# A change to a kernel

A Trainium2 kernel in raw Bass. Each change is traced through the code before it is run; then its result is given, and at the end why.

## The inputs

From the reference program:

~~~python
D_MODEL = 1024
BATCH = 1
SEQ = 512
DEPTH = 1
HEAD_DIM = 64
H_NSA = 4
H_DIL = 6
H_SB = 6
DIL_PAIRS = ((128, 1), (512, 4), (2048, 16))
N_DIL_GROUPS = len(DIL_PAIRS)
H_PER_DIL = H_DIL // N_DIL_GROUPS
CMP_LEN = 32
CMP_STRIDE = 16
CMP_HIDDEN = 128
SEL_BLOCK = 64
SEL_TOPK = 16
WIN_NSA = 512
Q_BLOCK = 128
D_FF = 4 * D_MODEL
N_SOFTMAX_HEADS = H_NSA + H_DIL
RMS_EPS = 1e-6
NEG_INF = -1e30
FORCE_BONUS = 1e4
NSA_Q_W = H_NSA * HEAD_DIM
NSA_KV_W = 6 * HEAD_DIM
NSA_GATE_W = 3 * H_NSA
DIL_W = 3 * H_DIL * HEAD_DIM
SB_W = 3 * H_SB * HEAD_DIM
D_PROJ = NSA_Q_W + NSA_KV_W + NSA_GATE_W + DIL_W + SB_W
PROJ_SPLITS = (NSA_Q_W, NSA_Q_W + NSA_KV_W, NSA_Q_W + NSA_KV_W + NSA_GATE_W,
               NSA_Q_W + NSA_KV_W + NSA_GATE_W + DIL_W)
D_CAT = (H_NSA + H_PER_DIL + H_SB) * HEAD_DIM
DEPTH_2 = 2
CHUNK = 64
N_MIXERS = 2
RWKV_HEAD = 64
RWKV_HEADS = D_MODEL // RWKV_HEAD
DECAY_LORA = 64
AAA_LORA = 64
MV_LORA = 32
GATE_LORA = 160
GN_EPS = 64e-5
CONV_WIDTH = 31
def setup_inputs(seed=0):
    out = dict(first_inputs(seed))
    for name, value in second_inputs(seed + 1).items():
        if name != "x":
            out[name + "_2"] = value
    return out
def setup_inputs(seed=0):
    import zlib
    import numpy as np
    out = dict(_drawn_inputs(seed))
    spreads = {}
    factors = {'norm_mix': 3.493,
     'qk_gain_nsa': 8.0,
     'qk_gain_dil': 8.0,
     'cmp_pe': 2.995,
     'mem_norm_g_2': 8.0,
     'norm_xattn_g_2': 8.0,
     'rwkv_w1_2': 3.434,
     'rwkv_w2_2': 3.43,
     'rwkv_ln_g_2': 3.316,
     'rwkv_ln_b_2': 8.0,
     'conv_b_in_2': 7.59,
     'conv_dw_b_2': 4.285,
     'conv_ln_g_2': 2.875,
     'conv_ln_b_2': 8.0,
     'conv_b_out_2': 5.16}
    for name, (base, spread) in spreads.items():
        noise = np.random.default_rng([zlib.crc32(name.encode()), seed]).standard_normal(out[name].shape)
        drawn = base * np.exp(spread * noise) if base else spread * noise
        out[name] = jnp.asarray(drawn.astype(out[name].dtype))
    for name, factor in factors.items():
        out[name] = (out[name] * factor).astype(out[name].dtype)
    return out
~~~

## The kernel

This version passes the check below. Parts that the changes do not touch are left out, as marked.

~~~python
from contextlib import ExitStack
import numpy as np
import concourse.bass as bass
from concourse import mybir
F32 = mybir.dt.float32
F32R = mybir.dt.float32r
ACT = mybir.ActivationFunctionType
ALU = mybir.AluOpType
AX = mybir.AxisListType
P = 128
T = 512
D = 1024
KD = D // P
HD = 64
NB = T // P
MEM = 256
RING = 4
# ... lines 18 to 22 left out
T_Q, T_CMP, T_KSEL, T_KWIN, T_V, T_DQ, T_DK, T_DV, T_SQ, T_SK, T_SV = 0, 2, 3, 4, 5, 6, 9, 12, 15, 18, 21
N_PROJ = 24
# ... lines 25 to 56 left out
    def __init__(self, nc, name):
        self.sem = nc.alloc_semaphore(name)
        self.base = 0
# ... lines 60 to 62 left out
    def __init__(self, signal):
        self.sem, self.base = signal.sem, signal.base
# ... lines 65 to 67 left out
    def __init__(self, k, start):
        self.k, self.at = k, start
    def tile(self, name, *shape, dtype=F32):
        self.k.tiles += 1
        t = self.k.nc.alloc_sbuf_tensor_at(f"{name}_{self.k.tiles}", [P, *shape], dtype, offset=self.at)
        self.at += 4 * int(np.prod(shape))
        return t
# ... lines 75 to 77 left out
    def __init__(self, nc):
        self.nc = nc
        self.signals, self.spare = {}, []
        self.tiles = 0
        self.chunk = 0
        self.first = self.limit = 0
    def tile(self, name, shape, dtype):
        self.tiles += 1
        return self.nc.sbuf_tensor(f"{name}_{self.tiles}", shape, dtype)
# ... lines 87 to 105 left out
    def vec(self, name, i):
        c = VEC[name] + i
        return self.vecs[:, c:c + 1]
# ... lines 109 to 114 left out
    def __init__(self, stack, k, name, *shape):
        self.hi = stack.enter_context(k.tile(f"{name}_hi", [P, *shape], F32R))
        self.lo = stack.enter_context(k.tile(f"{name}_lo", [P, *shape], F32R))
class Halves:
    def __init__(self, hi, lo):
        self.hi, self.lo = hi, lo
# ... lines 121 to 124 left out
    def __init__(self, k, a, hs, st):
        self.k, self.a, self.hs = k, a, hs
        self.sq_at = -(-k.nc.sbuf_base // 32) * 32
        self.hs_at, self.xg_at = self.sq_at - 2 * 4 * KD * T, self.sq_at + 2 * 4 * T
        self.sq, self.xg = st.enter_context(k.tile("sq0", [P, 2, T], F32)), st.enter_context(k.tile("xg0", [P, 2, T], F32))
        assert k.nc.sbuf_base == self.xg_at + 2 * 4 * T
        self.landed = [k.marks(f"x{m}_landed") for m in range(KD)]
        self.vecs, self.consts, self.made = k.marks("vecs_landed", "consts_landed", "made")
        self.marks = k.marks("squared", "squares_added", "ahead_hi", "ahead_lo")
        self.free, self.used, self.hi, self.lo = k.sig("bank_free", "chunk_used", "weights_hi", "weights_lo")
        self.hi, self.lo = k.marks("weights_hi", "weights_lo")
        self.slots = k.slots()
        self.handed = self.marks[3]
        k.advance(KD, "squared", "squares_added", "ahead_hi", "ahead_lo")
        k.advance(16, "vecs_landed", "consts_landed", *(f"x{m}_landed" for m in range(KD)))
        k.advance(2 + len(self.EPS), "made")
        k.advance(RING, "chunk_used")
        k.bias = {value: k.eps[:, n:n + 1] for n, value in enumerate(self.EPS)}
# ... lines 143 to 159 left out
            act.activation(self.hs.hi[:, m, :], k.x[:, m, :], ACT.Copy, scale=k.vec("norm_mix", m)).then_inc(hi.sem, 1)
# ... lines 161 to 181 left out
            v.scalar_tensor_tensor(self.hs.lo[:, m, :], k.x[:, m, :], k.vec("norm_mix", m), as_float(self.hs.hi[:, m, :]),
                                   ALU.mult, ALU.subtract).then_inc(lo.sem, 1)
# ... lines 184 to 226 left out
class Linear:
    def __init__(self, k, m_tiles, kt, src, act=None, vector=None, pool=None, width=T, feed=None, unroll=False,
# ... lines 229 to 231 left out
        self.width, self.feed, self.norm, self.bank, self.ready, self.unroll = width, feed, norm, bank, ready, unroll
# ... lines 233 to 259 left out
        used, free, hi_r, lo_r, fed = self.marks
# ... lines 261 to 279 left out
        used, free, hi_r, lo_r, fed = self.marks
        summed, root, inverse, added = self.norm_marks
# ... lines 282 to 367 left out
        used, free, hi_r, lo_r, fed = self.marks
# ... lines 369 to 374 left out
        used, free, hi_r, lo_r, fed = self.marks
# ... lines 376 to 381 left out
        used, through = self.marks[0], self.through(m)
# ... lines 383 to 400 left out
        used, free, hi_r, lo_r, fed = self.marks
        summed, root, inverse, added = self.norm_marks
# ... lines 403 to 427 left out
        used, free, hi_r, lo_r, fed = self.marks
# ... lines 429 to 445 left out
    def vector(self, e):
        k = self.k
        summed, root, inverse, added = self.norm_marks
        if self.feed is not None:
            self.feed.vector(e)
        if self.norm:
            e.wait_ge(root.sem, root(1))
            e.reciprocal(k.root[:, :], k.root[:, :]).then_inc(inverse.sem, 1)
# ... lines 454 to 486 left out
def copy_out(k, out, scale=1.0, width=T):
    used, free = k.marks("chunk_used", "bank_free")
    def act(e, i, j):
        e.wait_ge(used.sem, used(i * 4 + (j + 1)))
        e.activation(dyn(out, i * 4 + j)[:, 0:width], k.ps[:, j, 0:width], ACT.Copy, scale=scale).then_inc(free.sem, 1)
    return act
class ClosingTile:
    SIDES = (slice(0, T // 2), slice(T // 2, T))
    BLOCKS = ((0, 1), (2, 3))
    def __init__(self, k, last):
        self.k, self.last = k, last
        self.closing = k.marks("side_product", "side_added", "side_squared", "side_summed", "side_root", "side_inverse", "side_spread")
        k.advance(1, "side_product")
        k.advance(2, "side_added", "side_squared", "side_summed", "side_root", "side_inverse", "side_spread")
        assert last.held == 1 and last.m_tiles == KD and last.bank == 0 and KD * last.kt % 8 == 0
# ... lines 502 to 522 left out
        product, added, squared, summed, root, inverse, spread = self.closing
# ... lines 524 to 529 left out
        k, (product, added, squared, summed, root, inverse, spread) = self.k, self.closing
# ... lines 531 to 534 left out
    def tile(self, pe):
        k, last = self.k, self.last
        pe.wait_ge(last.evicted.sem, last.evicted(KD - 4 + RING))
        self.side(pe, 0, {})
        pe.wait_ge(last.added.sem, last.added(KD - 1))
        for b in range(4):
            pe.matmul(k.ps[:, 4 + b, 0:1], k.squares[:, b * P:(b + 1) * P], k.ones[:, 0:1], start=True, stop=False)
        pe.wait_ge(last.evicted.sem, last.evicted(KD - 1 + RING))
        self.side(pe, 1, {4: lambda pe: self.sums(pe, 0), 8: lambda pe: self.spreads(pe, 0)})
        self.sums(pe, 1)
        self.spreads(pe, 1)
    def squares(self, act):
        k, (product, added, squared, summed, root, inverse, spread) = self.k, self.closing
# ... lines 548 to 554 left out
    def evict(self, v, h):
# ... lines 556 to 562 left out
        v.tensor_tensor(x, x, self.k.ps[:, 3 - h, self.SIDES[h]], ALU.add).then_inc(added.sem, 1)
# ... lines 564 to 566 left out
    def inverted(self, v, h):
        k, root, inverse = self.k, self.closing[4], self.closing[5]
        v.wait_ge(root.sem, root(h + 1))
        v.reciprocal(k.root[:, 8 + 2 * h:10 + 2 * h], k.root[:, 2 * h:2 * h + 2]).then_inc(inverse.sem, 1)
# ... lines 571 to 573 left out
class Scratch:
    def __init__(self, squared, more=None):
        self.slots = [t[:, n, :] for t in (squared, more) if t is not None for n in range(2)]
        self.squared = squared
def residual(k, kt, src, tmp, per=1, bias=None, squares=True, gain=None, feed=None, early=None, bank=0, ready=None, prev=None,
             packed=False, fill=None, closing=False, interleaved=0, successor=None, joined=False):
    used, free, sq, ac = k.marks("chunk_used", "bank_free", "squared", "squares_added")
# ... lines 581 to 586 left out
    def vector(e, i, j):
# ... lines 588 to 594 left out
        if bias is None:
            ins = e.tensor_tensor(k.x[:, m, :], k.x[:, m, :], k.ps[:, bank + j, :], ALU.add)
        else:
            ins = e.scalar_tensor_tensor(k.x[:, m, :], k.x[:, m, :], k.vec(bias, m), k.ps[:, bank + j, :], ALU.add, ALU.add)
        ins.then_inc(free.sem, 1)
# ... lines 600 to 621 left out
    def act(e, i, j):
# ... lines 623 to 628 left out
        if gain is not None:
            e.activation(ahead.hi[:, m, :], k.x[:, m, :], ACT.Copy, scale=k.vec(gain, m)).then_inc(hi_r.sem, 1)
# ... lines 631 to 633 left out
    def pool(e, i, j):
# ... lines 635 to 640 left out
        else:
            e.wait_ge(ac.sem, ac(m))
            e.tensor_tensor(k.squares[:, :], k.squares[:, :], slots[m % depth], ALU.add).then_inc(ac.sem, 1)
# ... lines 644 to 655 left out
class Heads:
    TILES = [(T_Q, 0), (T_KSEL, 2), (T_KWIN, 3), (T_Q + 1, 0), (T_DQ, 4), (T_DK, 5), (T_DQ + 1, 4), (T_DK + 1, 5),
# ... lines 658 to 663 left out
    def __init__(self, k, a, pj, start, kc, vc, top, pr_at):
        self.k, self.a, self.pj, self.pr, self.vt, self.kc, self.vc = k, a, pj, pj.pr, pj.vt, kc, vc
# ... lines 666 to 686 left out
        pr, vt = self.pr, self.vt
# ... lines 688 to 690 left out
    def wait(self, e, name, n):
        e.wait_ge(self.s[name].sem, self.s[name](n))
    def done(self, ins, name, n=1):
        ins.then_inc(self.s[name].sem, n)
# ... lines 695 to 708 left out
        elif n in (7, 8):
            self.pj.wait(v, "z_ready", 16)
        v.wait_ge(self.pj.free.sem, self.pj.free(t + 1 + RING))
        at = self.pr[:, self.TILES[n][0], :].rearrange("p (b t) -> p b t", b=NB)
        self.done(v.tensor_tensor(self.sq[n], at, at, ALU.mult), "heads_squared")
    def raws(self, v):
        self.wait(v, "cmp_small", 48)
        v.wait_ge(self.pj.free.sem, self.pj.free(self.pj.TILES.index(T_CMP) + 1 + RING))
        kv = self.pr[:, T_CMP, :].rearrange("p (n j) -> p j n", j=16)
# ... lines 718 to 742 left out
    def root(self, act):
        k = self.k
        self.wait(act, "heads_summed", len(self.TILES))
# ... lines 746 to 819 left out
    def normed(self, v, t):
        tile, gain = self.TILES[t]
        self.wait(v, "heads_spread", t + 1)
        self.done(v.scalar_tensor_tensor(self.pr[:, tile, :], self.pr[:, tile, :], self.k.vec("gains", gain),
                                         self.k.ps[:, t % 2, :], ALU.mult, ALU.mult), "heads_normed")
# ... lines 825 to 830 left out
    def turn(self, pe, i):
# ... lines 832 to 837 left out
        for b in range(NB):
            mm = pe.transpose(self.k.ps[:, b0, b * P:(b + 1) * P], self.pr[:, V_TILES[i], b * P:(b + 1) * P], self.k.ident)
        self.done(mm, "values_turned")
    def turned(self, v, i):
        self.wait(v, "values_turned", i + 1)
        self.done(v.tensor_copy(self.vt[:, :, i, :], self.k.ps[:, 5 + i % 3, :].rearrange("p (b d) -> p b d", b=NB)),
                  "values_turned_out")
class Projection:
    H = 6
# ... lines 847 to 868 stand in the diff
            k.advance(count, *names)
    def linear(self, hs, ready):
        return Linear(self.k, N_PROJ, KD, hs, act=self.in_scalar, vector=self.in_vector, pool=self.in_pool,
                      fill=self.in_tensor, unroll=True, norm=True, ready=ready, middle=self.amid)
    def wait(self, e, name, n):
        e.wait_ge(self.s[name].sem, self.s[name](n))
    def done(self, ins, name, n=1):
        ins.then_inc(self.s[name].sem, n)
    def step(self, t):
        return divmod(t - self.FIRST, 3)
# ... lines 879 to 887 stand in the diff
        if h >= 0 and part == 0:
            if h:
                self.values(pe, h - 1)
            if h == self.H - 1:
                self.heads.turn_hidden(pe)
            for u in self.order(h):
                self.z(pe, u)
# ... lines 895 to 900 stand in the diff
            self.heads.compress(pe)
        elif t == N_PROJ - 3:
            self.heads.compressed(pe)
# ... lines 904 to 906 left out
            self.heads.spread(pe, q + 2)
            if q == 5:
                self.heads.key_sum(pe)
# ... lines 910 to 925 stand in the diff
        if h >= 0 and part == 0:
            if h:
                self.rounded(act, h - 1)
            if h == self.H - 1:
                self.heads.hidden_turned(act)
            self.absolutes(act, h)
        elif h >= 0 and part == 1:
            self.logarithms(act, h)
        elif h >= 0:
            self.softplus_rounded(act, h)
            if t == N_PROJ - 4:
# ... lines 937 to 942 stand in the diff
            self.heads.rounded(act)
        elif t == N_PROJ - 3:
            self.heads.key_squares(act)
            self.heads.key_root(act)
    def in_vector(self, v, i, j):
# ... lines 948 to 951 left out
        if t == N_PROJ - 3:
            self.heads.rests(v)
        elif t == N_PROJ - 2:
# ... lines 955 to 970 stand in the diff
            self.rest(v, h - 1)
        elif h >= 0 and part == 1:
            if t != N_PROJ - 2:
# ... lines 974 to 1002 left out
    def turn(self, pe, i):
        pe.wait_ge(self.free.sem, self.free(i + 1 + RING))
        for b in range(NB):
            mm = pe.transpose(self.k.ps[:, 5 + i, b * P:(b + 1) * P], self.pr[:, T_SV + i, b * P:(b + 1) * P], self.k.ident)
        self.done(mm, "transposed")
    def turned(self, act, i):
# ... lines 1009 to 1026 stand in the diff
        return t[:, c:c + w]
    def order(self, h):
        return [4 * h + i for i in ((0, 1, 2, 3) if h == 0 else (1, 2, 3, 0))]
    def place(self, u):
        return 4 * (u // 4) + self.order(u // 4).index(u)
    def bank(self, u):
        return 4 + u % 4
    def z(self, pe, u):
        h, kb = self.sticks[u]
        o, w = 64 * (h % 2), T - kb * P
        if h:
# ... lines 1038 to 1046 stand in the diff
        self.done(pe.matmul(self.k.ps[:, self.bank(u), 0:w], self.pr[o:o + 64, T_SK + h // 2, kb * P:(kb + 1) * P],
                            self.pr[o:o + 64, T_SQ + h // 2, kb * P:T], start=True, stop=False, skip_group_check=True),
                  "z_ready")
    def accumulate(self, pe, u):
# ... lines 1051 to 1057 left out
        for later in range(kb + 1, 4):
            for n, part in enumerate((self.parts.hi, self.parts.lo)):
                mm = pe.matmul(k.ps[:, self.bank(u), (later - kb) * P:T - kb * P], self.negs[:, 1, :],
                               self.cut(part, 4 * h + 3 - later, T - later * P), start=False, stop=(later == 3 and n == 1),
                               skip_group_check=True)
        self.done(mm, "log_weights")
    def values(self, pe, h):
        o = 64 * (h % 2)
        self.wait(pe, "weights_ready", 4 * h + 4)
        for kb in range(4):
            mm = pe.matmul(self.k.ps[o:o + 64, 4, kb * P:T], self.vt[:, kb, 4 + h // 2, o:o + 64],
                           self.cut(self.at, 4 * h + 3 - kb, T - kb * P), start=(kb == 0), stop=(kb == 3),
                           skip_group_check=True)
# ... lines 1071 to 1133 left out
class Softmax:
    NM, L, W, E, NMM, EL = range(6)
    def __init__(self, k, a, pj, heads, start):
        self.k, self.pj, self.heads = k, pj, heads
        self.pr, self.vt, self.cat, self.gates, self.kc, self.vc = pj.pr, pj.vt, pj.cat, pj.gates, heads.kc, heads.vc
        units = []
        for pair in range(2):
            for b, key in ((0, None), (1, T_KSEL), (2, T_KWIN)):
                for half in range(2):
                    units.append((T_Q + pair, half, key, (0, 64 * (b == 2)), 0, SLOPES[6 + 2 * pair + half]))
        for g in range(3):
            for j in range(2):
                units.append((T_DQ + g, j, T_DK + g, (1 + g, 64 * j), 1 + g, SLOPES[2 * g + j]))
        self.units, self.U = units, len(units)
        free = Arena(k, start.hs_at)
        heads.far = free.tile("dist", CST["fan"] - N_KEEP)
        self.dist = heads.far[:, 0:2048].rearrange("p (a t) -> p a t", a=4)
        self.dist_cmp = heads.far[:, 2048:2048 + 128].rearrange("p (a t) -> p a t", a=4)
        self.p_even, self.p_cmp, self.st = free.tile("sm_p", self.U - 4, T - P), free.tile("sm_pc", 2, 4, 32), free.tile("sm_st", 2, 6, 32)
        assert free.at <= start.hs_at + 2 * 4 * KD * T
        self.fourth = pj.sp[:, 0:T].rearrange("p (b t) -> p b t", b=NB)
        self.part = Linear(k, KD, 3, Halves(pj.cat.hi[:, 3:6, :], pj.cat.lo[:, 3:6, :]), packed=True, unroll=True)
# ... lines 1156 to 1175 left out
        bank, c = (0, 1, 2, 3, 0, 1)[u // 8 * 2 + u % 2], u % 8 // 2 * P
# ... lines 1177 to 1179 left out
    def tensor(self, pe):
        k, pr, vt, kc, vc, units = self.k, self.pr, self.vt, self.kc, self.vc, self.units
# ... lines 1182 to 1278 left out
    def vector(self, v):
        k, cat, gates, dist, dist_cmp, units = self.k, self.cat, self.gates, self.dist, self.dist_cmp, self.units
# ... lines 1281 to 1298 left out
        def weigh(n):
# ... lines 1300 to 1304 left out
            v.reciprocal(el[:, 0:12], l[:, 0:12]).then_inc(sm.sem, 1)
# ... lines 1306 to 1308 left out
            v.tensor_tensor(w[:, 0:12], el[:, 0:12], gates[:, n, :], ALU.mult).then_inc(wt.sem, 1)
# ... lines 1310 to 1312 left out
            v.reciprocal(nmm[:, 4:6], nmm[:, 2:4]).then_inc(sm.sem, 1)
# ... lines 1314 to 1320 left out
        def scale(n, some):
# ... lines 1322 to 1324 left out
        def taken(qb, n):
            m = 2 * qb + n
            part.wait_summed(v, m)
            v.tensor_tensor(k.x[:, m, :], k.x[:, m, :], k.ps[:, self.added_bank(qb, n), :], ALU.add).then_inc(added.sem, 1)
        def sums(qb, i):
            v.wait_ge(oh.sem, oh(3 * qb + i + 1))
            v.tensor_tensor(cat.lo[:, i, qb * P:(qb + 1) * P], k.ps[:, 6 + (3 * qb + i) % 2, 0:P],
                            as_float(cat.hi[:, i, qb * P:(qb + 1) * P]), ALU.subtract).then_inc(oe.sem, 1)
# ... lines 1333 to 1366 left out
    def scalar(self, act):
        k, cat, units, U, part, probs = self.k, self.cat, self.units, self.U, self.part, self.probs
        stats, width, pt, NM, L, E = self.stats, self.width, self.pt, self.NM, self.L, self.E
        NMM = self.NMM
# ... lines 1371 to 1377 left out
        def merged(qb):
            act.wait_ge(sm.sem, sm(5 * qb + 1))
            for j in range(2):
                act.activation(stats(qb, E)[:, j:6:2], stats(qb, NM)[:, 12 + j:18:2], ACT.Exp,
                               scale=-1.0, bias=stats(qb, NMM)[:, j:j + 1]).then_inc(mg.sem, 1)
# ... lines 1383 to 1435 left out
def first_block(k, a):
    nc = k.nc
    with ExitStack() as outer:
        tile = lambda st, name, *shape: st.enter_context(k.tile(name, [P, *shape], F32))
        top = nc.sbuf_usable_end // 64 * 64 - 4 * 12 * T
        cat = Arena(k, top).split("cat", 6, T)
        with ExitStack() as mixers:
            pr_at = -(-nc.sbuf_base // 32) * 32
            pr = tile(mixers, "proj", N_PROJ, T)
            assert nc.sbuf_base == pr_at + 4 * N_PROJ * T
            gates = tile(mixers, "gates", NB, 12)
            kc = tile(mixers, "kc", 32)
            vc = tile(mixers, "vc", 64)
            vt = tile(mixers, "values", NB, 7, P)
# ... lines 1450 to 1456 stand in the diff
                run(k, start, linear, projection, softmax)
                softmax.close()
                k.retire(*(f"x{m}_landed" for m in range(KD)), *Heads.NAMES)
        low = k.low
        k.retire("z_ready", "softplus_steps", "softplus_log",
                 "softplus_raw", "softplus_ready", "log_weights", "weights_raw", "weights_ready", "sb_out", "sb_out_taken",
                 "sb_out_hi", "gate_sums", "gates_made", "gates_masked", "biased", "weights", "small_steps")
# ... lines 1464 to 1483 left out
        used, free, whole_r, hi, lo = k.marks("chunk_used", "bank_free", "hidden_whole", "hidden_hi", "hidden_lo")
        def act(e, i, j, free=free, hi=hi):
# ... lines 1486 to 1499 left out
        stages.append(Linear(k, half, KD, k.ahead, act=act, vector=vector, norm=(n == 0), bank=4, prev=KD,
                             ready=ready if n == 0 else None))
# ... lines 1502 to 1507 left out
class Feed:
    def __init__(self, rec, i, whole, before=None):
        self.k, self.rec, self.i, self.whole, self.before = rec.k, rec, i, whole, before
        self.n = whole.shape[1]
        self.marks = rec.k.marks("mix_based", "mix_made", "fed_hi", "fed")
        self.handed = self.marks[3]
        rec.k.advance(KD, "mix_based", "mix_made", "fed_hi", "fed")
    def base(self, act, m):
# ... lines 1516 to 1520 left out
        act.activation(self.whole[:, m % self.n, :], rec.h[:, m, :], ACT.Copy, scale=rec.keep(self.i, m)).then_inc(based.sem, 1)
# ... lines 1522 to 1538 left out
class MixInputs:
    PARTS = ((1, 5, 0), (4, 6, 64), (5, 7, 192), (5, 4, 320))
    def __init__(self, rec, feed, last_square):
        k = rec.k
        self.k, self.rec, self.feed, self.last_square = k, rec, feed, last_square
        self.marks = k.marks("summed", "root", "inverse", "squares_added")
        self.squared, self.root_spread = k.marks("squared", "side_spread")
        k.advance(1, "summed", "root", "inverse", "side_spread")
# ... lines 1547 to 1552 left out
        summed, root, inverse, added = self.marks
# ... lines 1554 to 1574 left out
    def scalar(self, act):
        k, rec = self.k, self.rec
        summed, root, inverse, added = self.marks
        act.wait_ge(summed.sem, summed(1))
        act.activation(k.root[:, 0:NB], k.ps[:, 4:4 + NB, 0], ACT.Sqrt, scale=1.0 / D, bias=k.bias[1e-6]).then_inc(root.sem, 1)
# ... lines 1580 to 1599 left out
    def vector(self, v):
        k, rec = self.k, self.rec
        summed, root, inverse, added = self.marks
        v.wait_ge(root.sem, root(1))
        v.reciprocal(k.root[:, 8:8 + NB], k.root[:, 0:NB]).then_inc(inverse.sem, 1)
        rec.done(v.memset(rec.inner_w[64:65, :], 1.0), "constant_made")
        v.wait_ge(self.root_spread.sem, self.root_spread(1))
        def normed(m):
            rec.done(v.scalar_tensor_tensor(rec.h[:, m, :], k.x[:, m, :], k.vec("mix0", m), k.ps[:, 0, :], ALU.mult, ALU.mult),
                     "h_made")
# ... lines 1610 to 1631 left out
class Recurrence:
# ... lines 1633 to 1635 left out
    def __init__(self, k, a, low):
        self.k, self.a, self.low = k, a, low
        at = lambda kb: Arena(k, low + 1024 * kb)
# ... lines 1639 to 1647 left out
        self.gate, self.gate_rest = at(84).tile("gate", T), at(86).tile("gate_rest", T)
# ... lines 1649 to 1656 left out
        s.at = rates.at
# ... lines 1658 to 1670 left out
        self.W, self.Q, self.S = late.tile("W", NB, 2, 64), late.tile("Q", NB, 2, 64), late.tile("S", self.C, 64)
# ... lines 1672 to 1685 left out
    def wait(self, e, name, n):
        e.wait_ge(self.m[name].sem, self.m[name](n))
    def done(self, ins, name, n=1):
        ins.then_inc(self.m[name].sem, n)
# ... lines 1690 to 1721 left out
        used, self.free = k.marks("chunk_used", "bank_free")
# ... lines 1723 to 1763 left out
        k, wait, done = self.k, self.wait, self.done
# ... lines 1765 to 1784 left out
    def keys_scalar(self, act, i, j):
        k, wait, done = self.k, self.wait, self.done
# ... lines 1787 to 1792 left out
        act.activation(self.sq[:, t % 2, :], k.ps[:, j, :], ACT.Square, scale=k.vec("k_k", t)).then_inc(self.k_free.sem, 1)
# ... lines 1794 to 1851 left out
    def grow(self, act, p):
        k, wait, done = self.k, self.wait, self.done
        wait(act, "cumulated", p + 1)
        if p >= 2:
            wait(act, "vec", 4 * p - 4)
# ... lines 1857 to 1861 left out
        k, wait, done = self.k, self.wait, self.done
# ... lines 1863 to 1875 left out
        wait, done = self.wait, self.done
# ... lines 1877 to 1880 left out
        wait, done = self.wait, self.done
# ... lines 1882 to 1902 left out
        k, wait, done = self.k, self.wait, self.done
# ... lines 1904 to 1916 left out
        wait, done = self.wait, self.done
# ... lines 1918 to 1921 left out
        done(v.tensor_tensor(cut(K_), cut(K_), Em[:, :, 1:self.L + 1], ALU.mult), "vec")
        wait(v, "key_normed", p + 1)
        done(v.tensor_tensor(B_, A_, B_, ALU.mult), "vec")
        wait(v, "vec", 4 * p + 2)
        done(v.scalar_tensor_tensor(cut(A_), cut(A_), -1.0, E[:, :, 0:self.L], ALU.mult, ALU.mult), "vec")
        done(v.tensor_tensor(cut(B_), cut(B_), Em[:, :, 1:self.L + 1], ALU.mult), "vec")
# ... lines 1928 to 1946 left out
        k, wait = self.k, self.wait
# ... lines 1948 to 1960 left out
        at = slice(8 * (p % 4), 8 * (p % 4) + 8)
# ... lines 1962 to 1971 left out
        k, wait, done = self.k, self.wait, self.done
# ... lines 1973 to 1988 left out
    def solve_steps(self, v, batch):
        wait, done = self.wait, self.done
# ... lines 1991 to 2001 left out
        for s in range(31):
            rows, cols = 31 - s, s + 1
# ... lines 2004 to 2019 left out
        wait, done = self.wait, self.done
# ... lines 2021 to 2026 left out
        at = slice(8 * (p % 4), 8 * (p % 4) + 8)
# ... lines 2028 to 2034 left out
        k, wait, done = self.k, self.wait, self.done
# ... lines 2036 to 2047 left out
        k, wait, done = self.k, self.wait, self.done
# ... lines 2049 to 2052 left out
        for at, n in enumerate((2, 3, 0, 1)):
# ... lines 2054 to 2066 left out
        k, wait, done = self.k, self.wait, self.done
# ... lines 2068 to 2085 left out
        k, wait, done = self.k, self.wait, self.done
# ... lines 2087 to 2092 left out
        k, wait, done = self.k, self.wait, self.done
# ... lines 2094 to 2107 left out
        k, wait, done = self.k, self.wait, self.done
# ... lines 2109 to 2118 left out
        k, wait, done = self.k, self.wait, self.done
# ... lines 2120 to 2127 left out
        k, wait, done = self.k, self.wait, self.done
# ... lines 2129 to 2140 left out
        k, wait, done = self.k, self.wait, self.done
# ... lines 2142 to 2152 left out
        k, wait = self.k, self.wait
# ... lines 2154 to 2167 left out
        k, wait, done = self.k, self.wait, self.done
# ... lines 2169 to 2182 left out
        k, wait, done = self.k, self.wait, self.done
# ... lines 2184 to 2192 left out
        k, wait, done = self.k, self.wait, self.done
# ... lines 2194 to 2205 left out
        k, wait, done = self.k, self.wait, self.done
# ... lines 2207 to 2214 left out
        k, wait, done = self.k, self.wait, self.done
# ... lines 2216 to 2221 left out
        k, wait, done = self.k, self.wait, self.done
# ... lines 2223 to 2226 left out
        wait, done = self.wait, self.done
# ... lines 2228 to 2232 left out
        k, wait, done = self.k, self.wait, self.done
# ... lines 2234 to 2239 left out
        k, wait, done = self.k, self.wait, self.done
# ... lines 2241 to 2400 left out
    def __init__(self, k, a, low, done_with):
        self.k, self.a, self.used = k, a, done_with
        at = lambda kb: Arena(k, low + 1024 * kb)
        self.mem, self.sq = at(48).tile("mem", KD, MEM), at(40).tile("sqm", KD, MEM)
        self.root, self.bank = k.root[:, 0:MEM], k.ps[:, 5, 0:MEM]
        self.loaded, self.squared, self.added, self.summed, self.rooted, self.inverted = k.marks(
            "memory_loaded", "memory_squared", "memory_added", "memory_summed", "memory_root", "memory_inverse")
        k.advance(16, "memory_loaded")
        k.advance(KD, "memory_squared")
        k.advance(KD - 1, "memory_added")
        k.advance(1, "memory_summed", "memory_root", "memory_inverse")
# ... lines 2412 to 2432 left out
class GroupNorm:
    def __init__(self, k, a, recurrence, z, ms, room, late):
        self.k, self.a, self.z, self.ms = k, a, z, ms
        self.mem, self.memory_root = recurrence.memory.mem, recurrence.memory.root
        self.y, self.bonus, self.inner, self.inner_rest = recurrence.RA[:, 0], recurrence.vv, recurrence.inner_g, recurrence.inner_rest
        self.picks, self.rows = recurrence.spread, recurrence.rows
        self.gw_lo = Arena(k, room.at).tile("gate_w_lo", D, dtype=F32R)
        self.wb = room.tile("gwb", 2, D)
        self.gw_hi, self.gw_rest = late.tile("gate_w_hi", D, dtype=F32R), late.tile("gate_w_rest", D, dtype=F32R)
        self.sqt, self.rtt = room.tile("gsq", 2, T), room.tile("grt", T)
        self.marks = k.marks("gn_mean", "gn_centred", "gn_squared", "gn_summed", "gn_root", "gn_inverse", "gn_spread",
                             "lora_out", "gn_scaled", "gn_shifted", "gn_done", "z_hi", "z_lo")
        self.gains = k.marks("gn_w_rounded", "gn_w_lo", "gn_rounded", "gn_rest")
        k.advance(2, "gn_w_rounded", "gn_w_lo")
        k.advance(1, "gn_rounded", "gn_rest")
        self.memory = k.marks("normed", "fed_hi", "fed")
        self.loaded, self.inverted = k.marks("lora_loaded"), recurrence.memory.inverted
        self.splits = k.marks("weights_hi", "weights_lo")
        self.handed, self.fed = self.marks[12], self.memory[2]
        self.slots = k.slots()
        k.advance(KD, "gn_mean", "gn_centred", "gn_squared", "gn_summed", "gn_spread", "lora_out", "gn_scaled", "gn_shifted",
                  "gn_done", "z_hi", "z_lo", "normed", "fed_hi", "fed")
        k.advance(1, "gn_root", "gn_inverse")
        k.advance(16, "lora_loaded")
# ... lines 2457 to 2466 left out
    def gate(self, pe, m):
        k, nd, go, lo = self.k, self.marks[10], self.marks[7], self.gains[1]
        if m == 0:
            pe.wait_ge(lo.sem, lo(2))
        if m >= 3:
            pe.wait_ge(nd.sem, nd(m - 2))
        out, w = k.ps[:, 5 + m % 3, :], slice(m * P, (m + 1) * P)
        pe.matmul(out, self.gw_hi[:, w], self.inner.hi[:, :], start=True, stop=False)
        pe.matmul(out, self.gw_hi[:, w], self.inner.lo[:, :], start=False, stop=False)
        pe.matmul(out, self.gw_lo[:, w], self.inner.hi[:, :], start=False, stop=False)
        pe.matmul(out, self.gw_rest[:, w], self.inner_rest[:, :], start=False, stop=True).then_inc(go.sem, 1)
# ... lines 2478 to 2505 left out
    def scalar(self, act):
        k, y, ld = self.k, self.y, self.loaded
        me, ce, sq, va, rt, iv, sp_r, go, n1, n2, nd, zh, zl = self.marks
        normed, hi, fed = self.memory
# ... lines 2510 to 2548 left out
    def vector(self, v):
# ... lines 2550 to 2552 left out
        normed, hi, fed = self.memory
# ... lines 2554 to 2594 left out
class MemoryKeys:
    def __init__(self, k, km, vt, turned):
        self.k, self.km, self.vt, self.raw = k, km, vt, turned
        self.used, self.free, self.tr, self.te = k.marks("chunk_used", "bank_free", "transposed", "transposed_out")
        k.advance(4, "transposed", "transposed_out")
# ... lines 2600 to 2623 left out
class Attention:
    U = 16
    def __init__(self, k, km, vt, at):
        self.k, self.km, self.vt = k, km, vt
        self.q, small = at(0).tile("q", KD, T), at(16)
        self.p, self.st, self.pt = small.tile("xp", 4, MEM), small.tile("xst", 3, 16), at(80).tile("xpt", 2, 2, T)
        self.out = Halves(at(0).tile("os_hi", KD, T, dtype=F32R), at(64).tile("os_lo", KD, T, dtype=F32R))
        self.marks = k.marks("scores", "maxima", "exps", "sums_inverted", "scaled", "transposed", "transposed_out",
                             "pv_done", "mixer_out_hi", "mixer_out")
        self.handed = self.marks[9]
        k.advance(self.U, "scores", "maxima", "exps", "sums_inverted", "scaled")
        k.advance(self.U // 2, "transposed", "transposed_out", "pv_done", "mixer_out_hi", "mixer_out")
# ... lines 2636 to 2691 left out
    def vector_step(self, v, t):
        k, st = self.k, self.st
# ... lines 2694 to 2707 left out
    def scalar_step(self, act, t):
        k, st = self.k, self.st
        sc, mx, ex, rc, wt, tr, te, po, oh, oe = self.marks
        for u in self.units(t):
# ... lines 2712 to 2714 left out
            act.activation(self.p[:, u % 4, :], k.ps[:, u % 2, 0:MEM], ACT.Exp, bias=st[:, 0, u:u + 1],
                           accum_out=st[:, 1, u:u + 1]).then_inc(ex.sem, 1)
# ... lines 2717 to 2741 left out
class Conformer:
    PAIR_OPS = 2 * (TAPS - PE_TAPS)
    BOUNDS = (0, 0, 11, 31, 44, 64, 88, 108, 128)
    def __init__(self, k, at, top, ready, prev):
# ... lines 2746 to 2796 left out
    def inputs_vector(self, v, i, j):
# ... lines 2798 to 2809 left out
        v.scalar_tensor_tensor(u[:, f, TAPS - 1:], k.ps[:, 4 + j - 1, :], k.vec("cb_in", f), sg[:, f % 2, :],
                               ALU.add, ALU.mult).then_inc(self.free.sem, 2)
# ... lines 2812 to 2863 left out
    def diagonal(self, act, m):
# ... lines 2865 to 2868 left out
        for out, part in ((self.diag_hi[m % 2], as_float(self.taps_hi)), (self.diag_lo[m % 2], self.taps_lo)):
            for t in range(PE_TAPS):
                act.activation(out[:, t, :], self.k.ident, ACT.Copy, scale=part[:, m, t:t + 1]).then_inc(self.dg.sem, 1)
# ... lines 2872 to 2896 left out
    def memory_vector(self, v, i, j):
# ... lines 2898 to 2903 left out
        for m in range(KD):
            v.scalar_tensor_tensor(y[:, m, :], k.ps[:, 0, :], -1.0 / D, y[:, m, :], ALU.mult, ALU.add).then_inc(ce.sem, 1)
        v.wait_ge(rt.sem, rt(1))
        v.reciprocal(k.ps[:, 2, :], self.rt[:, :]).then_inc(iv.sem, 1)
# ... lines 2908 to 2919 left out
    def memory_scalar(self, act, i, j):
# ... lines 2921 to 2929 left out
        if m == 14:
            act.wait_ge(va.sem, va(1))
            act.activation(self.rt[:, :], k.ps[:, 1, :], ACT.Sqrt, scale=1.0 / D, bias=k.bias[1e-5]).then_inc(rt.sem, 1)
        if m == 15:
            for n in range(KD):
                act.wait_ge(n1.sem, n1(n + 1))
                act.activation(y[:, n, :], y[:, n, :], ACT.Silu, bias=k.vec("cln_b", n)).then_inc(n2.sem, 1)
# ... lines 2937 to 2999 left out
class FinalNorm(ClosingTile):
    def __init__(self, k, last, out):
        super().__init__(k, last)
        self.out = out
        self.stored = k.marks("final_normed", "stored")
# ... lines 3005 to 3008 left out
    def vector(self, v):
        k, normed = self.k, self.stored[0]
        def scaled(h, t):
            v.scalar_tensor_tensor(k.x[:, t, self.SIDES[h]], k.x[:, t, self.SIDES[h]], k.vec("final", t), k.ps[:, h, 0:T // 2],
                                   ALU.mult, ALU.mult).then_inc(normed.sem, 1)
# ... lines 3014 to 3027 left out
    def sync(self, sp):
        normed, stored = self.stored
        for h in range(2):
            for m in range(KD):
                sp.wait_ge(normed.sem, normed(KD * h + m + 1))
# ... lines 3033 to 3036 left out
def second_block(k, a, recurrence, result):
# ... lines 3038 to 3048 left out
    ms, km, vt = at(32).split("ms", KD, MEM), at(48).tile("km", KD, MEM), at(56).tile("vt", 2, D)
# ... lines 3050 to 3059 left out
    kv = Linear(k, 2 * KD, KD, ms, act=keys_scalar, width=MEM, ready=gn.fed, fill=gn.fill, unroll=True)
    out = residual(k, KD, z, tmp, gain="xattn0", ready=gn.handed, prev=0, fill=keys.turn, early=keys.turned)
    stages = [gn, kv, out]
    for layer in range(2):
# ... lines 3064 to 3073 left out
        kv = conformer.memory(again, ms)
# ... lines 3075 to 3105 left out
def chunks(w):
    K, M = w.shape
    per = -(-K // 1024)
    full = np.zeros((per * 1024, M), w.dtype)
    full[:K] = w
    return np.ascontiguousarray(full.reshape(per, 8, P, M // P, P).transpose(3, 0, 2, 1, 4)).reshape(-1, P, 1024)
def stream(w, early=0):
    K, M = w.shape
# ... lines 3114 to 3117 left out
    tiles = tiles.reshape(-1, 8, P, P)
    return np.ascontiguousarray(tiles.transpose(0, 2, 1, 3)).reshape(-1, P, 1024)
def interleave(w, pairs):
    K = w.shape[0]
    return w.reshape(K, 2, pairs, P).transpose(0, 2, 1, 3).reshape(K, -1)
def layout(i):
    c = lambda *s: np.arange(*s)
# ... lines 3125 to 3131 stand in the diff
    ffn = lambda l: [chunks(fw(l)[:, :2 * cut]), stream(n["ffn_w_out_2"][l][:cut], FFN_PARTS[0] - 4), chunks(fw(l)[:, 2 * cut:]),
                     stream(n["ffn_w_out_2"][l][cut:], FFN_PARTS[1] - 4)]
    wall = np.concatenate([chunks(w) if w.ndim == 2 else w for w in [
        w_in[:, cols.reshape(-1, P)[Projection.TILES].reshape(-1)], stream(n["w_out"][0][384:]), stream(n["w_out"][0][:384]),
# ... lines 3136 to 3156 left out
    lora_a = np.concatenate([w1, a1, a1, g1[:, :P], *[g1[:, P:]] * 4], axis=1)
    lora_b = np.zeros((4, P, D), lora_a.dtype)
    lora_b[0, :64], lora_b[1, :64], lora_b[1, 64:] = n["rwkv_w2_2"][0], n["rwkv_a2_2"][0], n["rwkv_a2_2"][0]
    lora_b[0, 64] = n["rwkv_w0_2"][0]
    lora_b[2], lora_b[3, :96] = n["rwkv_g2_2"][0][:P], np.concatenate([n["rwkv_g2_2"][0][P:]] * 3)
    w2 = n["cmp_w2"][0]
    return {
# ... lines 3164 to 3170 stand in the diff
        "lora_a": np.ascontiguousarray(lora_a.reshape(KD, P, 448).transpose(1, 0, 2)),
        "lora_b": np.ascontiguousarray(lora_b.transpose(1, 0, 2)),
    }
# ... lines 3174 to 3216 left out
~~~

## The check

Each version is built for the chip and then run in the instruction-level simulator with its race detector on. The run must end, and the outputs must be finite and agree with the reference within bounds. A version can fail by a data race, a semaphore race, a deadlock, NaN or inf, wrong values, a read of memory that it has not written, or a refusal by the build. The simulator fills memory that was never written with NaN and refuses most reads of bytes that still belong to an earlier tile.

## Change 1, to the kernel above

~~~diff
--- before.py
+++ after.py
@@ -847,22 +847,23 @@
     FIRST = 6
     START = (0, 128, 384, 768)
     HEADS = 9
+    TURN_GATES = 14
     TILES = [T_SV, T_SV + 1, T_SV + 2, T_SQ, T_SK, T_SQ + 1, T_SK + 1, T_SQ + 2, T_SK + 2] + \
         [t for t, _ in Heads.TILES] + [T_CMP, T_V, T_DV, T_DV + 1, T_DV + 2]
-    def __init__(self, k, a, st, pr, vt, gates, cat, hs, pieces):
-        self.k, self.a, self.pr, self.vt, self.gates, self.cat, self.h = k, a, pr, vt, gates, cat, pieces
+    def __init__(self, k, a, st, pr, vt, gates, cat):
+        self.k, self.a, self.pr, self.vt, self.gates, self.cat = k, a, pr, vt, gates, cat
         self.sticks = [(h, kb) for h in range(self.H) for kb in (3, 2, 1, 0)]
         tile = lambda name, *shape: st.enter_context(k.tile(name, [P, *shape], F32))
-        self.sp, self.at, self.gw, self.valid = tile("sb_sp", 1280), tile("sb_at", 1280), tile("gates_w", KD, 12), \
-            tile("valid", 1)
+        self.sp, self.at, self.valid = tile("sb_sp", 1280), tile("sb_at", 1280), tile("valid", 1)
         self.parts, self.negs = Split(st, k, "sb_parts", 1280), st.enter_context(k.tile("negs", [P, 2, P], F32R))
         self.used, self.free, self.inverse = k.marks("chunk_used", "bank_free", "inverse")
+        self.raw_gates = pr[0:12, T_DV, :]
         self.s = {n: k.marks(n) for n in (
-            "gate_w_loaded", "normed", "gate_sums", "gates_made", "gates_masked", "transposed", "transposed_out",
+            "valid_loaded", "gate_sums", "gates_made", "gates_masked", "transposed", "transposed_out",
             "z_ready", "softplus_steps", "softplus_log", "softplus_raw", "softplus_ready", "softplus_hi", "softplus_lo",
             "log_weights", "weights_raw", "weights_ready", "negs_made", "sb_out", "sb_out_taken", "sb_out_hi")}
         n = len(self.sticks)
-        for names, count in ((("gate_w_loaded",), 32), (("normed", "gate_sums"), KD), (("gates_made", "gates_masked"), 1),
+        for names, count in ((("valid_loaded",), 16), (("gate_sums", "gates_masked"), 1), (("gates_made",), 3),
                              (("transposed", "transposed_out"), 3), (("negs_made",), 2),
                              (("z_ready", "softplus_log", "softplus_raw", "softplus_ready", "softplus_hi", "softplus_lo", "log_weights",
                                "weights_raw", "weights_ready"), n), (("softplus_steps",), 2 * n), (("sb_out", "sb_out_taken", "sb_out_hi"), self.H)):
@@ -879,9 +880,6 @@
     def in_tensor(self, pe, t):
         if 2 <= t < 5:
             self.turn(pe, t - 2)
-        if 2 <= t < self.FIRST:
-            self.gate(pe, 2 * t - 4)
-            self.gate(pe, 2 * t - 3)
         h, part = self.step(t)
         if t == N_PROJ - 2:
             self.heads.wait(pe, "cmp_rt", 1)
@@ -895,6 +893,8 @@
         if h >= 0 and part == 2 and h < self.H - 1:
             for u in range(4 * h, 4 * h + 4):
                 self.accumulate(pe, u)
+        if t == self.TURN_GATES:
+            self.gate_sums(pe)
         if t == N_PROJ - 5:
             self.heads.sums(pe)
         elif t == N_PROJ - 4:
@@ -910,16 +910,11 @@
     def in_scalar(self, act, i, j):
         t = 4 * i + j
         if t == 0:
-            self.done(act.dma_start(self.gw[:, :, :], self.a["w_gate"]), "gate_w_loaded", 16)
-            self.done(act.dma_start(self.valid[:, :], self.a["valid"]), "gate_w_loaded", 16)
+            self.done(act.dma_start(self.valid[:, :], self.a["valid"]), "valid_loaded", 16)
             self.done(act.activation(self.negs[:, 0, :], self.k.negtri, ACT.Copy), "negs_made")
             self.done(act.activation(self.negs[:, 1, :], self.k.negones[:, :], ACT.Copy), "negs_made")
         if 2 <= t < 5:
             self.turned(act, t - 2)
-        if t == self.FIRST - 1:
-            self.wait(act, "gate_sums", KD)
-            self.done(act.activation(self.gates[:, :, :], self.k.ps[:, 4, 0:64].rearrange("p (b g) -> p b g", b=NB)[:, :, 0:12],
-                                     ACT.Sigmoid), "gates_made")
         h, part = self.step(t)
         if t == self.FIRST + 1:
             self.heads.load(act)
@@ -937,6 +932,10 @@
                 self.heads.root(act)
             if h < self.H - 1:
                 self.weights(act, h)
+        if t == self.TURN_GATES:
+            self.wait(act, "gate_sums", 1)
+            self.done(act.activation(self.gates[:, :, :], self.k.ps[:, 5, 256:320].rearrange("p (b g) -> p b g", b=NB)[:, :, 0:12],
+                                     ACT.Exp, scale=-1.0), "gates_made")
         if t == N_PROJ - 4:
             self.heads.gelu(act)
             self.heads.near_distances(act)
@@ -955,16 +954,24 @@
             self.softplus(v, h)
         v.wait_ge(self.used.sem, self.used(t + 1))
         out = self.pr[:, self.TILES[t], :]
-        if T_SQ <= self.TILES[t] < T_SK:
+        if self.TILES[t] == T_KSEL:
+            for tile, o in ((T_KSEL, 0), (T_KWIN, 64)):
+                for at in (0, 64):
+                    ins = v.tensor_tensor(self.pr[at:at + 64, tile, :], k.ps[o:o + 64, j, :], k.root[o:o + 64, :], ALU.mult)
+            ins.then_inc(self.free.sem, 1)
+        elif self.TILES[t] == T_KWIN:
+            v.tensor_tensor(self.raw_gates, k.ps[0:12, j, :], k.root[0:12, :], ALU.mult).then_inc(self.free.sem, 1)
+        elif T_SQ <= self.TILES[t] < T_SK:
             v.scalar_tensor_tensor(out, k.ps[:, j, :], 0.125, k.root[:, :], ALU.mult, ALU.mult).then_inc(self.free.sem, 1)
         else:
             v.tensor_tensor(out, k.ps[:, j, :], k.root[:, :], ALU.mult).then_inc(self.free.sem, 1)
-        if 1 <= t < 5:
-            self.normed(v, 2 * t - 2)
-            self.normed(v, 2 * t - 1)
-        if t == self.FIRST - 1:
+        if t == self.TURN_GATES + 1:
             self.wait(v, "gates_made", 1)
-            self.wait(v, "gate_w_loaded", 32)
+            self.done(v.tensor_scalar(self.gates[:, :, :], self.gates[:, :, :], 1.0, None, ALU.add), "gates_made")
+            self.wait(v, "gates_made", 2)
+            self.done(v.reciprocal(self.gates[:, :, :], self.gates[:, :, :]), "gates_made")
+            self.wait(v, "gates_made", 3)
+            self.wait(v, "valid_loaded", 16)
             at = self.gates[:, 0, :].rearrange("p (a c) -> p a c", a=2)[:, :, 0:2]
             self.done(v.tensor_scalar(at, at, self.valid[:, 0:1], None, ALU.mult), "gates_masked")
         if h >= 1 and part == 0:
@@ -1009,18 +1016,10 @@
         self.wait(act, "transposed", i + 1)
         self.done(act.activation(self.vt[:, :, 4 + i, :], self.k.ps[:, 5 + i, :].rearrange("p (b d) -> p b d", b=NB), ACT.Copy),
                   "transposed_out")
-    def normed(self, v, m):
-        if m >= 2:
-            self.wait(v, "gate_sums", m - 1)
-        self.done(v.scalar_tensor_tensor(self.h[:, m % 2, :], self.k.x[:, m, :], self.k.vec("norm_mix", m), self.k.root[:, :],
-                                         ALU.mult, ALU.mult), "normed")
-    def gate(self, pe, m):
-        if m == 0:
-            self.wait(pe, "gate_w_loaded", 32)
-        self.wait(pe, "normed", m + 1)
+    def gate_sums(self, pe):
+        pe.wait_ge(self.free.sem, self.free(self.TILES.index(T_KWIN) + 1 + RING))
         for b in range(NB):
-            mm = pe.matmul(self.k.ps[:, 4, b * 16:b * 16 + 12], self.h[:, m % 2, b * P:(b + 1) * P], self.gw[:, m, :],
-                           start=(m == 0 and b == 0), stop=(m == KD - 1), skip_group_check=True)
+            mm = pe.transpose(self.k.ps[:, 5, 256 + 16 * b:268 + 16 * b], self.raw_gates[:, b * P:(b + 1) * P], self.k.ident[0:12, 0:12])
         self.done(mm, "gate_sums")
     def cut(self, t, u, w):
         c = self.START[u % 4]
@@ -1038,9 +1037,7 @@
             self.wait(pe, "weights_raw", u - 3)
             if u % 4 == 0:
                 self.wait(pe, "sb_out_taken", h)
-        elif u == 0:
-            self.wait(pe, "gates_made", 1)
-        else:
+        elif u:
             self.wait(pe, "transposed_out", u)
         if u % 4 == 0:
             pe.wait_ge(self.free.sem, self.free(self.TILES.index(T_SK + h // 2) + 1 + RING))
@@ -1450,7 +1447,7 @@
             with ExitStack() as st:
                 hs = Split(st, k, "h", KD, T)
                 start = Start(k, a, hs, st)
-                projection = Projection(k, a, st, pr, vt, gates, cat, hs, start.xg)
+                projection = Projection(k, a, st, pr, vt, gates, cat)
                 linear = projection.linear(hs, start.handed)
                 heads = Heads(k, a, projection, start, kc, vc, top, pr_at)
                 softmax = Softmax(k, a, projection, heads, start)
@@ -3125,7 +3122,9 @@
     w_in = np.asarray(i["w_in"])[0]
     q0, kv0, g0, d0, s0 = 0, 256, 640, 652, 1804
     kv = lambda n: c(kv0 + 64 * n, kv0 + 64 * n + 64)
-    cols = np.concatenate([c(0, 256), kv(0), kv(1), kv(2), kv(2), kv(4), kv(4), kv(3), kv(5), c(d0, s0), c(s0, s0 + 1152)])
+    gate_cols, none = c(g0, d0).reshape(2, 2, 3).transpose(0, 2, 1).reshape(-1), np.full(P - 12, w_in.shape[1])
+    w_in = np.concatenate([w_in, np.zeros((D, 1), w_in.dtype)], axis=1)
+    cols = np.concatenate([c(0, 256), kv(0), kv(1), kv(2), kv(4), gate_cols, none, kv(3), kv(5), c(d0, s0), c(s0, s0 + 1152)])
     n = {m: np.asarray(v) for m, v in i.items()}
     fw = lambda l: interleave(n["ffn_w_in_2"][l], F2 // P)
     cut = FFN_PARTS[0] * P
@@ -3164,7 +3163,6 @@
         "x": act(n["x"][0]), "mem": act(n["mem_2"][0]), "wall": wall,
         "vecs": np.ascontiguousarray(np.concatenate([vecs[m] for m, _ in VEC_SIZES], axis=1)),
         "consts": constants(), "valid": (np.arange(P)[:, None] >= 31).astype(np.float32),
-        "w_gate": np.ascontiguousarray(w_in[:, g0:d0].reshape(KD, P, 2, 2, 3).transpose(1, 0, 2, 4, 3).reshape(P, KD, 12)),
         "cmp_w1": np.ascontiguousarray(n["cmp_w1"][0].reshape(2, 32, 64, 128).transpose(0, 2, 1, 3)).reshape(P, 32, 128),
         "cmp_w2": np.ascontiguousarray(np.concatenate([w2[0], w2[0], w2[1]], axis=1)),
         "cmp_pe": np.ascontiguousarray(n["cmp_pe"][0].transpose(0, 2, 1)).reshape(P, 32),
~~~

### Trace

1. The diff in order.
- Projection fields: `gw` and the `h` pieces go, `TURN_GATES = 14` and `raw_gates = pr[0:12, T_DV, :]` arrive. `valid_loaded` counts 16, `gate_sums` 1, `gates_made` 3, `gates_masked` 1.
- `in_tensor`: the per-tile `gate` calls go, and `gate_sums` comes at t=14.
- `in_scalar`: the `w_gate` DMA and the Sigmoid at t=5 go, and an Exp from bank 5, columns 256:320, comes at t=14.
- `in_vector`: T_KSEL eviction writes two proj tiles in four instructions, T_KWIN eviction writes `raw_gates`, and the gate arithmetic moves to t=15.
- `normed` goes, and `gate` becomes four transposes.
- `z`: unit 0 loses its `gates_made` wait.
- Host: columns are packed, and `w_gate` goes.

2. Host columns. Tile 3 is kv(2), kv(4), which is 128 columns. Tile 4 is 12 gate columns plus 116 copies of index 2956, the appended zero column. `none` is computed before the concatenate, so the index is right. Tiles 5, 6..14 and 15..23 keep their numbers. The order `reshape(2, 2, 3).transpose(0, 2, 1)` equals the old `transpose(1, 0, 2, 4, 3)` of pair, branch, half. The mask on `(a c)`, columns 0:2, still selects branch 0.

3. Position of the tiles. TILES has 9 entries, then T_Q at 9, T_KSEL 10, T_KWIN 11, T_Q+1 12, and T_DV at 21. At t=10, j=2, the loop writes `pr[0:64]` and `pr[64:128]` of T_KSEL from PSUM rows 0:64, then the same for T_KWIN from rows 64:128. This restores the duplicated keys. Are the operands legal? One input is PSUM and one is SBUF, both starting at `o`; the output starts at 0 or 64. The Vector rule about start quadrants concerns two SBUF inputs, and the Trainium skill's Vector engine page treats the output's quadrant separately from the inputs'. Nothing here is an offending pair.

4. Only the fourth write increments `free`. The four run on one Vector queue, which is strict FIFO, and write disjoint destinations. A wait on the last one's completion is asked to cover three earlier ones. The page's drain text says the next operation does not start until the pipe empties, but also says that this is no visibility fence for an unsynchronised same-engine read. Here the readers use a semaphore of a later instruction. No printed same-engine read goes without a wait: `v.wait_ge(self.pj.free.sem, self.pj.free(t + 1 + RING))` precedes the squares. The count stays one per tile, so bank reuse and `free(12 + RING)` remain in step.

5. `raw_gates`. The writer is the t=11 eviction. `gate_sums` waits for `free(11 + 1 + RING)`, exactly that write. The next writer is T_DV at t=21 on Vector; Vector already passed `gates_made` 1 at t=15, Act made that after `gate_sums` 1, and that follows the transposes. This closes the write-after-read. Whether Heads scratch from `pr_at` lies over T_DV is in left-out lines.

6. Transposes. Input is [12, 128], identity is [12, 12], output is [128, 12] at columns 256+16b..268+16b, with the last block ending at 316. The Act view 256:320 cut to 12 reads only written words. The dtypes are all fp32. The shapes fit.

7. Numerics. Exp(-z), plus 1, reciprocal gives the sigmoid. `gates_made`: Act gives 1, `tensor_scalar` 2, `reciprocal` 3, each waited for before the next in-place use. No other increment can meet wait 1, since Vector's own come after it. The total of 3 matches the advance. `valid_loaded` 16 is one DMA. Left-out softmax waits cannot be judged.

8. What does bank 5 hold at t=14? `divmod(8, 3)` is (2, 2), so PE has just accumulated units 8..11. Unit 9 has bank 4 + 1 = 5, kb=2, width 256, columns 0:256. The transposes use 256:316, so bytes are disjoint. They clear the bank's written bits, but unit 9's group ended with `stop` and its next user, z(13), has `start=True`. No partial sum is lost.

9. Is the bank itself ordered? `z` takes `weights_raw` (u-3) as the release of the bank, so unit 9's reader finishes at `weights_raw` 10. `gate_sums` waits only for `free` of tile 11. On the printed lines, PE can transpose into bank 5 while `self.weights(act, 2)` is still reading unit 9 from it. On silicon, one bank and quadrant touched by two engines at once raises a collision, disjoint columns included. This suspicion does not close at bank granularity, only at byte granularity.

10. The second meeting. Act's gate Exp follows `weights(act, 2)`. PE at t=15 does `values(2)`, then z(13) in bank 5 after `weights_raw` 10. No wait names `gates_made`, so z(13) may write columns 0:256 while Act reads 256:316. Again the bytes are disjoint and the bank is shared. z(13)'s start clears bits, not data, so the gate values survive.

11. Removed waits. z(0) in bank 4 lost `gates_made`; the old gate sums that lived there are gone. It still waits for T_SK's eviction, which reads `k.root`, so the norm's PSUM work is earlier. Units 1..3 keep `transposed_out`. Act's t=5 wait for `gate_sums` protected `h` pieces in `start.xg`, which nobody in this class uses now. The squares made in `start.sq` fed the root that evictions depend on. What `heads.load` writes is left out.

12. Deadlock. PE at t=14 needs the eviction of tile 11, Act at t=14 needs PE's transposes, Vector at t=15 needs Act's Exp. None points forwards in tile order. PE's accumulation needs `softplus_rounded`, which Act issues earlier in the same call. There is no cycle.

13. Weighing. Values, counts, shapes and bits hold. The riskiest access is the transposes into bank 5 beside unit 9's read, with z(13) beside the gate Exp second. Column range `256 + 16 * b` keeps both disjoint in bytes, the printed waits do not keep them apart by bank. Softmax's `c = u % 8 // 2 * P` also places several units in columns of one bank, though its waits are left out. If the race check goes by bank, a data race is the first failure; if by bytes, nothing printed fails. The forecast leans narrowly to a pass, with B as the alternative.

Verdict before the run: it passes the check (chance of passing: 58 in 100).

### Result

The version failed with a data race.

~~~text
PsumBankConflict: PSUM bank conflict (core 0): Activation READ(ps) and the earlier PE WRITE(ps) both use PSUM bank 5, partitions 0-31, and nothing orders them: the earlier instruction is PE instruction #457 and engine Activation is only synchronized with PE instructions through #439.
Prior Instruction I-668 :  PE Matmult out=[dt.float32@ps_set+2864:[[4096, 128], [1, 12]]] in=[dt.float32@consts_set:[[1238, 12], [1, 12]], dt.float32@proj_7_set+6528:[[12288, 12], [1, 128]]] start_tensor_calc=True stop_tensor_calc=True is_transpose=True tile_size=(32, 128) tile_position=(0, 0)  update:S[gate_sums]++1
Current Instruction I-2167 : ACT Activation wait:S[sb_out]>=2 out=[dt.float32@sb_at_17_set+128:[[1280, 128], [1, 256]]] in=[dt.float32@ps_set+2560:[[4096, 128], [1, 256]], 0, 1, 0] func=ActivationFunctionType.Exp  update:S[weights_raw]++1
~~~

## Trying a fix

Step 9 found this fault. The earlier instruction, PE #457, is the first `gate_sums` transpose, at `ps_set+2864`, which is bank 5. Activation is synchronized with PE only through #439. Its Exp reads unit 9's 256 columns at `ps_set+2560`. Step 10's z(13) has the same gap.

~~~diff
--- before.py
+++ after.py
@@ -889,4 +889,6 @@
             if h == self.H - 1:
                 self.heads.turn_hidden(pe)
+            if t == self.TURN_GATES + 1:
+                self.wait(pe, "gates_made", 1)
             for u in self.order(h):
                 self.z(pe, u)
@@ -1019,4 +1021,5 @@
     def gate_sums(self, pe):
         pe.wait_ge(self.free.sem, self.free(self.TILES.index(T_KWIN) + 1 + RING))
+        self.wait(pe, "weights_raw", 4 * self.step(self.TURN_GATES)[0] + 2)
         for b in range(NB):
             mm = pe.transpose(self.k.ps[:, 5, 256 + 16 * b:268 + 16 * b], self.raw_gates[:, b * P:(b + 1) * P], self.k.ident[0:12, 0:12])
~~~

`weights_raw` 10 puts the transposes after Act's read of unit 9, and `gates_made` 1 puts z(13) after the gate Exp. Act's weights need `accumulate`, which PE issues before `gate_sums`, so no cycle shows, and Vector adds to `gates_made` only after its own wait for 1. No count changes. The left-out body of `weights` could hide another wait, and a later fault, such as scratch over T_DV, may still appear. A pass is likelier. Chance of passing: 80 in 100.

The patched version passed the check.

The run confirms that the two waits together pass the check; the patched version was not run on a chip. "the first `gate_sums` transpose" is false: 2864 = 5·512 + 256 + 16·3, so b=3, the last. The patch cures the fault: PE no longer touches bank 5 during unit 9's weights Exp or during the gate Exp. That `weights_raw` 10 marks unit 9's read rests on the left-out body of `weights`; the printed wait of `z` for `u - 3` counts it the same way. The `gates_made` wait could also stand in `z` at u=13; no run tested that hunk alone.

## Why change 1 failed

The deciding rule, one bank × 32-partition quadrant for one engine at a time whatever the columns, is in the Trainium skill's PSUM page. Before the change the gate sums had bank 4 ahead of unit 0, and z(0) waited for `gates_made`.

A chip would be exposed too (not run): by that page overlapping accesses raise `PSUM_COLLISION` and the reader mostly gets wrong data.

The trace in hindsight. Step 9 found the exact pair, and step 13 then left it open: "If the race check goes by bank, a data race is the first failure; if by bytes, nothing printed fails". The check's text does not state the granularity, but the skill's PSUM rule guards by bank × quadrant, not by address. Together with the lone `free` wait in `gate_sums`, that rule should have tipped the forecast to a failure before the run.

Step 10's second conflict, z(13) against the gate Exp, rests on the same rule and is likely real in the failing version, though no run reported it. The patched version orders it with `gates_made` 1 before z(13) at t=15.

To carry over. When a change puts a small PSUM result into spare columns of a bank that another engine reads or writes, look for a wait that orders the two by bank and quadrant. Disjoint columns do not close the question.
